# A change to a kernel

A Trainium2 kernel in raw Bass. Each change is traced through the code before it is run; then its result is given, and at the end why.

## The inputs

From the reference program:

~~~python
D_MODEL = 1024
BATCH = 1
SEQ = 512
DEPTH = 2
DA_HEADS = 4
DA_QK_DIM = 64
DA_V_DIM = 2 * DA_QK_DIM
DA_QK_WIDTH = DA_HEADS * 2 * DA_QK_DIM
DA_WIDTH = DA_HEADS * DA_V_DIM
ROPE_THETA = 500000.0
ROT_DIM = DA_QK_DIM // 4
Q_BLOCK = 128
HG_HEADS = 4
HG_K_DIM = 128
HG_V_DIM = 128
HG_K_WIDTH = HG_HEADS * HG_K_DIM
HG_V_WIDTH = HG_HEADS * HG_V_DIM
HG_CHUNK = 64
FFN_HIDDEN = -(-8 * D_MODEL // (3 * 256)) * 256
NORM_EPS = 1e-6
IN_SIZES = (DA_QK_WIDTH, DA_QK_WIDTH, DA_WIDTH,
            HG_K_WIDTH, HG_K_WIDTH, HG_K_WIDTH, HG_V_WIDTH, HG_V_WIDTH,
            D_MODEL, D_MODEL)
IN_WIDTH = sum(IN_SIZES)
D_MIX = D_MODEL
HEAD_DIM = 64
D_SC = D_MIX // 4
D_ATT = D_MIX // 2
D_CC = D_MIX // 4
N_Q_HEADS = D_ATT // HEAD_DIM
N_KV_HEADS = 2
GQA_GROUP = N_Q_HEADS // N_KV_HEADS
SC_WIDTH = 3
CC_WIDTH = 31
WINDOW = 128
BLOCK = 128
ROPE_THETA_2 = 10000.0
D_FF = 2816
LN_EPS = 1e-5
ALPHA = (2.0 * DEPTH) ** 0.25
BETA = (8.0 * DEPTH) ** -0.25
def setup_inputs(seed=0):
    out = dict(first_inputs(seed))
    for name, value in second_inputs(seed + 1).items():
        if name != "x":
            out[name + "_2"] = value
    return out
def setup_inputs(seed=0):
    import zlib
    import numpy as np
    out = dict(_drawn_inputs(seed))
    spreads = {}
    factors = {'da_norm': 4.342,
     'hg_norm': 6.102,
     'ffn_norm': 2.739,
     'attn_sink_2': 8.0,
     'cc_conv_b_2': 8.0,
     'cc_ln_g_2': 8.0,
     'cc_ln_b_2': 8.0}
    for name, (base, spread) in spreads.items():
        noise = np.random.default_rng([zlib.crc32(name.encode()), seed]).standard_normal(out[name].shape)
        drawn = base * np.exp(spread * noise) if base else spread * noise
        out[name] = __import__('jax').numpy.asarray(drawn.astype(out[name].dtype))
    for name, factor in factors.items():
        out[name] = (out[name] * factor).astype(out[name].dtype)
    return out
~~~

## The kernel

This version passes the check below. Parts that the changes do not touch are left out, as marked.

~~~python
import itertools
import math
from contextlib import ExitStack
import numpy as np
import concourse.bass as bass
from concourse import mybir
F32 = mybir.dt.float32
F32R = mybir.dt.float32r
U8 = mybir.dt.uint8
I32 = mybir.dt.int32
ALU = mybir.AluOpType
ACT = mybir.ActivationFunctionType
AXX = mybir.AxisListType.X
P = 128
D_MODEL = 1024
SEQ = 512
DEPTH = 2
KT = D_MODEL // P
FF = 2816
FT = FF // P
CHUNK = 8
DOWN_ROWS = FT - CHUNK
DOWN_ORDER = (4, 5, 6, 7, 0, 1, 2, 3)
IN_ORDER = tuple(range(KT))
# ... lines 25 to 28 left out
ALPHA = (2.0 * DEPTH) ** 0.25
# ... lines 30 to 35 left out
N_PROJ, N_AB, N_WO, N_GU, N_DOWN = 48, 8, 8, 2 * FT, FT
CH1 = N_PROJ + N_AB + N_WO + N_GU + N_DOWN
CENTRED = (0, 1, 2, 5, 3, 4, 6, 7)
# ... lines 39 to 59 left out
T2_SB, T2_SC, T2_SH, T2_Q, T2_K, T2_V, T2_CA, T2_CG = 0, 2, 4, 6, 10, 11, 12, 14
CC_TAPS = 31
IN_TILES = (12, 14, 13, 15, 6, 10, 11, 7, 8, 2, 4, 9, 3, 5, 0, 1)
N_FIRST = 7
# ... lines 64 to 72 left out
C_AN, C_FN, C_DN, C_HN, C_LBF, C_LBB, C_LAM, C_LI, C_OLI = 0, 8, 16, 20, 24, 28, 32, 36, 37
C_FIN = 38
NP1 = C_FIN + KT
C2_G = (0, 16, 32)
# ... lines 77 to 84 left out
def row(t, i):
    if isinstance(i, int):
        return t[:, i, :]
    return t[:, bass.ds(i, 1), :].rearrange("p a b -> p (a b)")
# ... lines 89 to 92 left out
def par(t, L, i):
    if isinstance(i, int):
        return t[:, L, i:i + 1]
    return t[:, L, bass.ds(i, 1)]
def cube(ap, b=P):
    return ap.rearrange("p (a b) -> p a b", b=b)
def build(nc, a_parked, a_x, a_wts, a_par1, a_par2, a_pos, a_c1, a_m1, a_c2, a_out):
    ctx = ExitStack()
    with ctx:
# ... lines 102 to 108 left out
        KB = 1024
        x_base = offset[0]
        x = place("x", [P, KT, SEQ])
        h_hi = place("h_hi", [P, KT, SEQ], F32R)
        h_lo = place("h_lo", [P, KT, SEQ], F32R)
        raw = place("raw", [P, 2, CHUNK * P])
        w_hi = place("w_hi", [P, 2, CHUNK, P], F32R)
        w_lo = place("w_lo", [P, 2, CHUNK, P], F32R)
        m_base = offset[0]
        M = place("M", [P, 48, SEQ])
        hid_hi = place("hid_hi", [P, FT, SEQ], F32R, at=m_base)
        hid_lo = place("hid_lo", [P, FT, SEQ], F32R, at=m_base + FT * 2 * KB)
# ... lines 121 to 129 left out
        par2 = place("par2", [P, 2, NP2])
        epsc = place("epsc", [P, 5])
        small = place("small", [P, 72])
# ... lines 133 to 152 left out
        rstd = tmp("rstd", 18)
        lnt = tmp("lnt", 19)
        stg = [tmp(f"stg{i}", 20 + i) for i in range(4)]
        mask_in = tmp("mask_in", 24, 2)
        squared = [tmp(f"squared{i}", 20 + i) for i in range(KT)]
        mu, mu_sq = tmp("mu", 28), tmp("mu_sq", 29)
# ... lines 159 to 181 left out
        PAD = CC_TAPS // 2
        up = tmp2("cc_padded", [P, 2, SEQ + 2 * PAD])
# ... lines 184 to 193 left out
        pT2 = [[tmp2(f"window_pT{j}{i}", [P, 3 * P]) for i in range(2)] for j in range(2)]
        cc = tmp2("cc_out", [P, 2, SEQ])
        high2 = (small[:, 0:2], small[:, 2:4])
# ... lines 197 to 202 stand in the diff
        ps += [ctx.enter_context(nc.psum_tensor(f"ps{i}", [P, SEQ], F32)) for i in range(5, 8)]
        rt = tmp("rt0", 26), tmp("rt1", 29)
        def view(t, off, *dims):
# ... lines 206 to 217 left out
        def sem(name):
            return ctx.enter_context(nc.semaphore(name))
# ... lines 220 to 226 left out
        s_wlo = sem("w_lo_ready")
        s_used = sem("chunk_used")
        s_bank = sem("bank_taken")
        s_pair = sem("pair_taken")
        s_ab = sem("ab_taken")
        s_xr = sem("x_ready")
        s_xp = sem("x_before_ln_ready")
# ... lines 234 to 247 left out
        s_musq = sem("mean_squared")
        s_mus = sem("mean_copied")
        s_xm = sem("mean_taken_by_pool")
        s_rstd = sem("rstd_ready")
        s_tg = sem("gate_scaled")
        s_silu = sem("silu_ready")
        s_hidf = sem("hidden_ready")
        s_hidh = sem("hidden_hi_ready")
        s_hidl = sem("hidden_lo_ready")
# ... lines 257 to 314 left out
        s_out = sem("output_written")
        s_xa = sem("x_scaled_by_final_norm")
# ... lines 317 to 322 stand in the diff
        q_vTp = sem("v2_transposed")
        q_vT = sem("v2_T_ready")
# ... lines 325 to 348 left out
        def layer1(L):
# ... lines 350 to 352 left out
            gu = wo + N_WO // 2
# ... lines 354 to 389 left out
        def _(eng):
# ... lines 391 to 397 left out
            def split_hi(pair, s):
                eng.wait_ge(s_raw[s], (pair + 1) * 16)
                eng.wait_ge(s_used, pair * 2 + s + 1)
                act(w_hi[:, s].rearrange("p a b -> p (a b)"), raw[:, s, :], ACT.Copy).then_inc(s_whi, 1)
# ... lines 402 to 405 left out
            def split_chunk(c):
                split_hi(c // 2, c % 2)
            def h_hi_of(version, i, k, gain):
                eng.wait_ge(s_xr, 8 * version + i + 1)
                act(h_hi[:, k, :], x[:, k, :], ACT.Copy, scale=gain(k)).then_inc(s_hhi, 1)
            def square(source, value, i, k):
                eng.wait_ge(source, value)
                act(squared[i][:], x[:, k, :], ACT.Square).then_inc(s_sq, 1)
# ... lines 414 to 420 left out
            def rstd_of(n, bank, width, eps_col):
                eng.wait_ge(s_squ, n + 1)
                act(lnt[:], bank[:], ACT.Ln, bias=epsc[:, eps_col:eps_col + 1], scale=1.0 / width)
                eng.drain()
                act(rstd[:], lnt[:], ACT.Exp, scale=-0.5).then_inc(s_rstd, 1)
            def statistics(n, pair):
# ... lines 427 to 450 stand in the diff
            eng.wait_ge(s_first, 48)
            eng.wait_ge(s_pre, 1)
            act(small[:, 16:32], small[:, 0:16], ACT.Exp).then_inc(s_sin, 1)
            split_hi(0, 0)
            split_hi(0, 1)
            eng.wait_ge(s_pre, 2)
            act(sin1[:], stg[2][:], ACT.Sin)
            act(cos1[:], stg[3][:], ACT.Sin).then_inc(s_sin, 1)
            eng.preload_act_table_set("natural_log_exp_and_others")
            eng.wait_ge(s_x, 16)
            for L in range(DEPTH):
# ... lines 462 to 469 left out
                act(small[:, 36:38], ps[6][:, 0:2], ACT.Exp).then_inc(s_lame, 1)
                def front_exp(h):
                    hh = L * HEADS + h
                    eng.wait_ge(g_zc, hh + 1)
                    act(KKs[h % 2][:], ZC[:], ACT.Exp, scale=-1.0).then_inc(g_e1, 1)
# ... lines 475 to 613 left out
                def merge(j, end):
                    for s in range(2):
# ... lines 616 to 621 left out
                        act(row(mg_hi, j * 2 + s), stg[s][:], ACT.Copy).then_inc(s_hhi, 1)
                eng.wait_ge(s_bank, L * N_PROJ + N_PROJ + 2)
# ... lines 624 to 632 left out
                g0, c0 = (C_FIN, 0) if L == DEPTH - 1 else (C_AN, L + 1)
                next_stage(2 * L + 2, p_down * 2 + DOWN_ROWS, DOWN_ORDER, lambda k: par(par1, c0, g0 + k),
                           L < DEPTH - 1)
            eng.dma_start(moves2[:], a_c2[:, 0:5 * P].rearrange("p (a b) -> p a b", b=P)).then_inc(s_const2, 16)
            eng.dma_start(band[:], a_c2[:, 5 * P:8 * P]).then_inc(s_const2, 16)
            eng.dma_start(cos2[:], a_c2[:, 8 * P:8 * P + SEQ]).then_inc(s_const2, 16)
# ... lines 639 to 658 stand in the diff
                        eng.wait_ge(s_xn, n * KT + j + 1)
                        act(x[:, k, :], x[:, k, :], ACT.Identity, scale=par(par2, L, C2_G[i] + k),
# ... lines 661 to 681 stand in the diff
                    eng.wait_ge(q_sk, L * QB + p // QB + 1)
                    if p >= 2:
# ... lines 684 to 689 left out
                def scale(p):
# ... lines 691 to 695 left out
                def copy_out(p):
# ... lines 697 to 701 left out
                    for i in range(2):
                        last = act(pT2[j][i][:, f0:f1], ps[(5, 2)[i]][:, f0:f1], ACT.Copy)
                    last.then_inc(q_pT, 1)
# ... lines 705 to 711 stand in the diff
                        eng.preload_act_table_set("natural_log_exp_and_others")
                for p in range(PAIRS + 1):
                    for n in chunks_done_before(p):
                        split_chunk(in0 + n + 2)
# ... lines 716 to 719 left out
                    if p == 0:
                        eng.wait_ge(q_vTp, L + 1)
                        act(vt2[:], ps[7][:], ACT.Copy).then_inc(q_vT, 1)
# ... lines 723 to 732 left out
                    if p == PAIRS - 1:
                        for i in range(2):
                            eng.wait_ge(q_ccx, L * 2 + i + 1)
                            act(usc[:, i, 1:1 + SEQ], cc[:, i, :], ACT.Square).then_inc(q_ccq, 1)
# ... lines 737 to 739 left out
                act(rstd[:], lnt[:], ACT.Exp, scale=-0.5).then_inc(q_ccr, 1)
                eng.preload_act_table_set("silu_and_others")
                for i in range(2):
                    eng.wait_ge(q_ccn, L * 2 + i + 1)
                    act(cc[:, i, :], cc[:, i, :], ACT.Silu, scale=par(par2, L, C2_CG + i),
                        bias=par(par2, L, C2_CLB + i))
                    eng.drain()
                    mixed_hi(6 + i, cc[:, i, :])
                eng.wait_ge(q_pv, P0 + PAIRS)
# ... lines 749 to 755 stand in the diff
        def _(eng):
            def add_squares(n, lo=1, hi=KT - 1):
                for i in range(lo, hi):
                    eng.wait_ge(s_sq, n * KT + i + 1)
                    eng.drain()
                    last = eng.tensor_tensor(squared[0][:], squared[0][:], squared[i][:], ALU.add)
# ... lines 762 to 764 left out
            for L in range(DEPTH):
                add_all_squares(2 * L)
                def cosines(h):
                    hh = L * HEADS + h
                    eng.wait_ge(s_bank, projected(L, h, T_K))
# ... lines 770 to 772 left out
                    eng.tensor_tensor(kr[:], row(M, T_K + h), cos1[:], ALU.mult).then_inc(s_rc, 1)
                cosines(0)
                for h in range(HEADS):
                    hh = L * HEADS + h
                    KK, BE = KKs[h % 2], BEs[h % 2]
                    eng.wait_ge(s_bank, projected(L, h, T_BG))
                    eng.tensor_scalar(row(M, T_BG + h), row(M, T_BG + h), GATE_FLOOR, None, ALU.max).then_inc(g_bc, 1)
# ... lines 780 to 800 left out
            eng.wait_ge(s_rstd, 5)
# ... lines 802 to 807 left out
            def layer_norm(i, L, order):
                n = 3 * L + i
                for j in range(1, 4):
                    eng.wait_ge(s_xp, n * 5 + j + 1)
                    eng.drain()
                    last = eng.tensor_tensor(sq[0][:], x[:, order[0], :] if j == 1 else sq[0][:], x[:, order[j], :],
                                             ALU.add)
                last.then_inc(s_xs, 1)
                add_squares(5 + n, 1, 6)
                eng.wait_ge(s_xc, n * KT + 6)
                eng.tensor_tensor(sq[1][:], x[:, order[4], :], x[:, order[5], :], ALU.add)
                eng.wait_ge(s_xc, n * KT + 7)
                eng.drain()
# ... lines 821 to 826 stand in the diff
                layer_norm(0, L, DOWN_ORDER)
                for t in range(QB):
# ... lines 829 to 838 left out
        def _(eng):
            tt, ts, stt = eng.tensor_tensor, eng.tensor_scalar, eng.scalar_tensor_tensor
            for s in (s_wlo, s_used, s_bank, s_pair, s_ab):
                eng.sem_inc(s, 2)
            def split_lo(pair, s):
                eng.wait_ge(s_whi, pair * 2 + s + 1)
                tt(w_lo[:, s].rearrange("p a b -> p (a b)"), raw[:, s, :],
                   w_hi[:, s].rearrange("p a b -> p (a b)").bitcast(F32), ALU.subtract).then_inc(s_wlo, 1)
            def split_chunk(c):
                split_lo(c // 2, c % 2)
            def h_lo_of(hv, i, k, gain):
                eng.wait_ge(s_hhi, 8 * hv + i + 1)
                stt(h_lo[:, k, :], x[:, k, :], gain(k), h_hi[:, k, :].bitcast(F32),
                    ALU.mult, ALU.subtract).then_inc(s_hlo, 1)
            def next_stage(c0, order, bank, hv, gain):
                for i, k in enumerate(order):
                    eng.wait_ge(s_used, c0 + i + 3)
                    tt(x[:, k, :], x[:, k, :], bank(k)[:], ALU.add).then_inc(s_xr, 1)
                    split_chunk(c0 + i + 2)
                    h_lo_of(hv, i, k, gain)
            def down_rows(pair0):
# ... lines 860 to 890 stand in the diff
            eng.wait_ge(s_first, 48)
            tt(small[:, 16:24], par1[:, 0, C_LBF:C_LBF + 8], par1[:, 1, C_LBF:C_LBF + 8], ALU.max)
            eng.drain()
            tt(small[:, 0:8], par1[:, 0, C_LBF:C_LBF + 8], small[:, 16:24], ALU.subtract)
            tt(small[:, 8:16], par1[:, 1, C_LBF:C_LBF + 8], small[:, 16:24], ALU.subtract)
            eng.drain()
            eng.sem_inc(s_pre, 1)
# ... lines 898 to 939 left out
            for L in range(DEPTH):
# ... lines 941 to 1002 left out
                def first(j, s, split=True):
# ... lines 1004 to 1060 left out
                for h in range(HEADS):
# ... lines 1062 to 1190 left out
                    tt(row(oa_lo, h), stg[0][:], row(oa_hi, h).bitcast(F32), ALU.subtract).then_inc(s_olo, 1)
# ... lines 1192 to 1198 left out
                with eng.Fori(0, N_AB // 2) as j:
                    for s in range(2):
                        n = j * 2 + s
                        eng.wait_ge(s_used, (p_ab + j) * 2 + s + 3)
                        eng.wait_ge(s_msig, L * KT + n + 1)
                        tt(stg[s][:], ps[2 * s][:], row(M, j + T_GATES[s]), ALU.mult)
                        tt(stg[2 + s][:], ps[2 * s + 1][:], row(M, j + T_GATES[2 + s]), ALU.mult).then_inc(s_ab, 1)
                        split_lo(p_ab + j + 1, s)
                        eng.drain()
                        tt(stg[s][:], stg[s][:], stg[2 + s][:], ALU.add).then_inc(s_m, 1)
                        eng.wait_ge(s_hhi, (3 * L + 1) * KT + n + 1)
                        tt(row(mg_lo, n), stg[s][:], row(mg_hi, n).bitcast(F32), ALU.subtract).then_inc(s_hlo, 1)
                next_stage(p_wo * 2, IN_ORDER, lambda k: ps[k % 2], 3 * L + 2, lambda k: par(par1, L, C_FN + k))
                gate_up(p_gu, L, 2 * L + 2)
# ... lines 1213 to 1226 stand in the diff
                    if j >= 5:
                        eng.drain()
                    eng.wait_ge(s_used, c0 + j + 3)
                    evacuate(k).then_inc(s_xp if j < 5 else s_xc, 1)
                    if j == 4:
# ... lines 1232 to 1234 left out
                        centre(0).then_inc(s_xc, 1)
                        centre(1).then_inc(s_xc, 1)
                    elif j == 5:
# ... lines 1238 to 1273 stand in the diff
                    for _ in range(n):
                        i, t = divmod(next(taps), CC_TAPS)
                        if i == 2:
# ... lines 1277 to 1282 left out
                        else:
                            eng.drain()
                            last = stt(y, shifted, w, y, ALU.mult, ALU.add)
                            if t == CC_TAPS - 1:
                                last.then_inc(q_ccb, 1)
# ... lines 1288 to 1294 stand in the diff
                    tt(usc[:, i, 1:1 + SEQ], row(M, T2_SC + i), row(M, T2_SH + i), ALU.mult)
                    eng.drain()
                    ts(ysc[:, i, :], usc[:, i, 0:SEQ], par(par2, L, i * SC_TAPS + C2_SW), None, ALU.mult)
# ... lines 1298 to 1301 left out
                def short_output(i):
                    eng.drain()
                    eng.wait_ge(s_bank, bank0 + IN_TILES.index(T2_SB + i) + 3)
                    tt(ysc[:, i, :], ysc[:, i, :], row(M, T2_SB + i), ALU.mult).then_inc(q_y, 1)
                def mixed_lo(k, src):
                    eng.wait_ge(q_mhi, L * KT + MIX_ORDER.index(k) + 1)
                    tt(mixed[:, MIXED[k][1], :], src, mixed[:, MIXED[k][0], :].bitcast(F32),
                       ALU.subtract).then_inc(q_mlo, 1)
                def rotate_k(g):
# ... lines 1311 to 1314 left out
                    tt(kk2[:, g, :], kk2[:, g, :], ktmp[:, g, :], ALU.add).then_inc(q_q, 1)
                def rotate_q(t):
# ... lines 1317 to 1320 left out
                    tt(q2[t % 2][:], q2[t % 2][:], qtmp[:], ALU.add).then_inc(q_q, 1)
                def masked_max(p):
# ... lines 1323 to 1325 left out
                    for i in range(2):
                        eng.tensor_tensor_reduce(held(scored[j][i], p % QB), sc[:, i, f0:f1], band[:, f0:f1], DA_SCALE,
                                                 -3.0e38, ALU.add, ALU.max, high2[j][:, i:i + 1])
                    eng.drain()
                    stt(bias2[j], high2[j], -1.0, sinks2[:, 2 * t:2 * t + 2], ALU.mult, ALU.min).then_inc(q_nm, 1)
# ... lines 1331 to 1337 stand in the diff
                    eng.memset(usc[:, :, a:a + 1], 0.0)
                ts(sinks2, par2[:, L, C2_SINK:C2_SINK + 8], -1.0, None, ALU.mult)
                split_chunk(in0 + 3)
# ... lines 1341 to 1356 left out
                for p in range(PAIRS + 1):
# ... lines 1358 to 1374 left out
                    if p == 15:
# ... lines 1376 to 1379 left out
                        for i in range(2):
                            stt(cc[:, i, :], ps[6][:], -1.0 / 256, cc[:, i, :], ALU.mult, ALU.add).then_inc(q_ccx, 1)
# ... lines 1382 to 1388 left out
                for i in range(2):
                    tt(cc[:, i, :], cc[:, i, :], rstd[:], ALU.mult).then_inc(q_ccn, 1)
                mixed_lo(1, ysc[:, 1, :])
                for i in range(2):
                    mixed_lo(6 + i, cc[:, i, :])
# ... lines 1394 to 1401 stand in the diff
            def three(out, s, b, hi, lo, start, stop):
                mm(out, w_hi[:, s, b, :], hi, start=start, stop=False, skip_group_check=True)
                mm(out, w_hi[:, s, b, :], lo, start=False, stop=False, skip_group_check=True)
                return mm(out, w_lo[:, s, b, :], hi, start=False, stop=stop, skip_group_check=True)
            def chunk(out, s, k0=0, n=CHUNK, b0=0, hi=h_hi, lo=h_lo):
                for k in range(n):
                    last = three(out, s, b0 + k, hi[:, k0 + k, :], lo[:, k0 + k, :], k == 0, k == n - 1)
                return last
            def first_pair(pair0, banks, split0, order, bank_free, sums, sums_after=0):
                for s in range(2):
                    eng.wait_ge(s_wlo, pair0 * 2 + s + 3)
                    bank_free(s)
                    for i, k in enumerate(order):
                        if s == 0:
                            eng.wait_ge(s_hlo, split0 + i + 1)
                        last = three(banks[s][:], s, k, h_hi[:, k, :], h_lo[:, k, :], i == 0, i == KT - 1)
# ... lines 1418 to 1448 stand in the diff
                    for s in range(2):
                        eng.wait_ge(s_wlo, pair * 2 + s + 3)
# ... lines 1451 to 1457 stand in the diff
            def down(pair0, f, centre=None):
                eng.wait_ge(s_pair, FT * (f + 1) + 1)
                def turn(j, first):
                    for s in range(2):
                        eng.wait_ge(s_wlo, (pair0 + j) * 2 + s + 3)
                        hi, lo = row(hid_hi, j * 2 + s), row(hid_lo, j * 2 + s)
                        for n in DOWN_ORDER:
                            if first and s == 0 and n == 2:
                                eng.wait_ge(s_pair, FT * (f + 1) + 2)
                            last = three(ps[n][:], s, n, hi, lo, first and s == 0, False)
                        last.then_inc(s_used, 1)
                eng.wait_ge(s_hidl, FT * (f + 1) - 2)
# ... lines 1470 to 1473 left out
                for i, n in enumerate(DOWN_ORDER):
                    s = i % 2
                    eng.wait_ge(s_wlo, pair0 * 2 + DOWN_ROWS + i + 3)
# ... lines 1477 to 1487 left out
            for L in range(DEPTH):
# ... lines 1489 to 1661 left out
                with eng.Fori(1, N_AB // 2) as j:
                    for s in range(2):
                        eng.wait_ge(s_wlo, (p_ab + j) * 2 + s + 3)
                        eng.wait_ge(s_ab, L * N_AB + j * 2 + s + 1)
                        chunk(ps[2 * s][:], s, n=4, b0=0, hi=oa_hi, lo=oa_lo)
                        chunk(ps[2 * s + 1][:], s, n=4, b0=4, hi=ob_hi, lo=ob_lo).then_inc(s_used, 1)
                merged0 = 8 * (3 * L + 1)
                for n in range(N_WO):
                    s = n % 2
                    eng.wait_ge(s_wlo, p_wo * 2 + n + 3)
# ... lines 1672 to 1679 left out
                    last.then_inc(s_used, 1)
                def wo_bank(s):
                    eng.wait_ge(s_xr, 8 * (2 * L + 1) + KT - 1 + s)
                gate_up(p_gu, L, lambda: first_pair(p_gu, ps[0:2], 8 * (3 * L + 2), IN_ORDER, wo_bank,
                                                    lambda: stats(2 * L + 1)))
                down(p_down, L)
# ... lines 1686 to 1710 stand in the diff
                    chunk(ps[n % 2][:], n % 2).then_inc(s_used, 1)
                def partner_of_q(t):
                    eng.wait_ge(s_bank, bank0 + IN_TILES.index(T2_Q + t) + 3)
                    if t >= 2:
                        eng.wait_ge(q_mlo, L * KT + t - 1)
                    mm(ps[6 + t % 2][:], moves2[:, 0, :], row(M, T2_Q + t), start=True, stop=True).then_inc(q_qsw, 1)
                def copies_of_k():
                    eng.wait_ge(s_bank, bank0 + IN_TILES.index(T2_K) + 3)
# ... lines 1719 to 1725 stand in the diff
                n = N_FIRST - 1
                eng.wait_ge(s_wlo, in0 + n + 3)
                eng.wait_ge(s_bank, bank0 + n + 1)
# ... lines 1729 to 1732 left out
                last.then_inc(s_used, 1)
                filled = itertools.count()
                def fill(steps):
                    for _ in range(steps):
# ... lines 1737 to 1739 left out
                        if k == 0:
                            eng.wait_ge(s_wlo, in0 + n + 3)
                            eng.wait_ge(s_bank, bank0 + n + 1)
                        last = three(ps[s][:], s, k, h_hi[:, k, :], h_lo[:, k, :], k == 0, k == KT - 1)
                        if k == KT - 1:
                            last.then_inc(s_used, 1)
# ... lines 1746 to 1830 left out
                for n in range(2, N_OUT2):
                    s = n % 2
                    eng.wait_ge(s_wlo, p_out * 2 + n + 3)
                    j = n - 2
                    if j < 5:
                        eng.wait_ge(s_xp, (3 * L + 1) * 5 + j + 1)
                    else:
                        eng.wait_ge(s_xc, (3 * L + 1) * KT + CENTRED.index(j) + 1)
                    out_steps(s, 0, 6)
# ... lines 1840 to 1849 stand in the diff
    ones = np.ones((P, P), np.float32)
    half = 8
# ... lines 1852 to 1888 left out
def feed_forward(w_gu, w_down):
    gu = by_output(w_gu).reshape(2, FT, P, CHUNK, P).transpose(1, 0, 2, 3, 4)
    rows = w_down.reshape(FT, P, KT, P)
    last = rows[DOWN_ROWS:].transpose(2, 1, 0, 3)[list(DOWN_ORDER)]
    return [gu.reshape(N_GU, P, CHUNK, P), rows[:DOWN_ROWS], last]
def tiles(v):
    return v.reshape(-1, P).T
def kernel(**inputs):
# ... lines 1897 to 1929 left out
    par2 = np.zeros((P, 2, NP2), np.float32)
# ... lines 1931 to 1954 left out
~~~

## The check

Each version is built for the chip and then run in the instruction-level simulator with its race detector on. The run must end, and the outputs must be finite and agree with the reference within bounds. A version can fail by a data race, a semaphore race, a deadlock, NaN or inf, wrong values, a read of memory that it has not written, or a refusal by the build. The simulator fills memory that was never written with NaN and refuses most reads of bytes that still belong to an earlier tile.

## Change 1, to the kernel above

~~~diff
--- before.py
+++ after.py
@@ -197,6 +197,7 @@
         bias2 = (small[:, 4:6], small[:, 6:8])
         sums2 = (small[:, 8:10], small[:, 10:12])
         sinks2 = small[:, 16:24]
+        folded_sums = small[:, 24:26]
         ps = [ctx.enter_context(nc.psum_tensor(f"ps{i}", [P, SEQ], F32)) for i in range(3)]
         sc = ctx.enter_context(nc.psum_tensor("sc", [P, 2, SEQ], F32))
         ps += [sc[:, 0, :], sc[:, 1, :]]
@@ -317,6 +318,11 @@
         s_mu = sem("feature_sums_ready")
         s_xc = sem("x_centered")
         s_xn = sem("x_normalized")
+        s_fhi = sem("centred_hi_ready")
+        s_flo = sem("centred_lo_ready")
+        s_fold = sem("centred_tile_used")
+        s_fst = sem("gain_and_bias_sums_ready")
+        s_fg = sem("centred_gate_scaled")
         q_sk = sem("sink_columns_written")
         q_y = sem("sc_output_ready")
         q_ksw = sem("k_copies_ready")
@@ -427,24 +433,26 @@
                 split_hi(pair + 1, 0)
                 rstd_of(n, ps[7], D_MODEL, 0)
                 split_hi(pair + 1, 1)
-            def gate_up(pair0, f, scaled):
-                def turn(j, split_done=False):
+            def gate_up(pair0, f, scaled, folded=None):
+                def turn(j, splits=(0, 1), folded=None):
                     for t in range(2):
                         pair = pair0 + j * 2 + t
                         n = f * FT + j * 2 + t
-                        if t == 1 or not split_done:
-                            split_hi(pair + 1, 0)
-                            split_hi(pair + 1, 1)
+                        for s in splits if t == 0 else (0, 1):
+                            split_hi(pair + 1, s)
                         if scaled:
                             eng.wait_ge(s_tg, n + 1)
                             act(stg[t][:], stg[t][:], ACT.Silu).then_inc(s_silu, 1)
+                        elif folded is not None and t == 0:
+                            eng.wait_ge(s_fg, folded + 1)
+                            act(stg[0][:], stg[0][:], ACT.Silu, bias=folded_sums[:, 1:2]).then_inc(s_silu, 1)
                         else:
                             eng.wait_ge(s_used, pair * 2 + 3)
                             act(stg[t][:], ps[2 * t][:], ACT.Silu).then_inc(s_silu, 1)
                         eng.wait_ge(s_hidf, n + 1)
                         act(row(hid_hi, j * 2 + t), stg[t][:], ACT.Copy).then_inc(s_hidh, 1)
                 eng.preload_act_table_set("silu_and_others")
-                turn(0, split_done=scaled)
+                turn(0, splits=() if scaled else (0, 1) if folded is None else (1,), folded=folded)
                 with eng.Fori(1, FT // 2) as j:
                     turn(j)
                 eng.preload_act_table_set("natural_log_exp_and_others")
@@ -639,20 +647,26 @@
             eng.dma_start(sin2[:], a_c2[:, 8 * P + SEQ:8 * P + 2 * SEQ]).then_inc(s_const2, 16)
             def layer_norm(i, L, c0, order):
                 n = 3 * L + i
-                squares = 0
-                for j in range(KT):
+                to_matmul = n < 3 * DEPTH - 1
+                def centred(q):
+                    k = order[CENTRED[q]]
+                    square(s_xc, n * KT + q + 1, q, k)
+                    if to_matmul:
+                        act(h_hi[:, k, :], x[:, k, :], ACT.Copy, scale=par(par2, L, C2_G[i] + k)).then_inc(s_fhi, 1)
+                for j in range(KT - 1):
                     split_chunk(c0 + j + 2)
-                    while squares < {4: 3, 5: 6, 6: 7, 7: 8}.get(j, 0):
-                        square(s_xc, n * KT + squares + 1, squares, order[CENTRED[squares]])
-                        squares += 1
+                    for q in {4: range(3), 5: range(3, 6), 6: (6,)}.get(j, ()):
+                        centred(q)
+                centred(7)
+                split_chunk(c0 + 9)
                 eng.wait_ge(s_mu, n + 1)
-                act(mu_sq[:], ps[5][:], ACT.Square, scale=1.0 / D_MODEL).then_inc(s_musq, 1)
                 act(mu[:], ps[5][:], ACT.Copy, scale=1.0 / D_MODEL).then_inc(s_mus, 1)
+                eng.drain()
+                act(mu_sq[:], mu[:], ACT.Square).then_inc(s_musq, 1)
                 eng.wait_ge(s_var, n + 1)
                 act(lnt[:], lnt[:], ACT.Ln, bias=epsc[:, 4:5])
                 eng.drain()
-                act(rstd[:], lnt[:], ACT.Exp, scale=-0.5).then_inc(s_rstd, 1)
-                to_matmul = n < 3 * DEPTH - 1
+                act(ps[4][:], lnt[:], ACT.Exp, scale=-0.5).then_inc(s_rstd, 1)
                 for j in range(KT + 1):
                     if j < KT:
                         k = order[j]
@@ -661,21 +675,30 @@
                             bias=par(par2, L, C2_B[i] + k)).then_inc(s_xr, 1)
                     if j and to_matmul:
                         k = order[j - 1]
+                        q = CENTRED.index(j - 1)
+                        if q < KT - 1:
+                            eng.wait_ge(s_fold, n * (KT - 1) + q + 1)
+                        else:
+                            eng.wait_ge(s_used, c0 + KT + 3)
                         eng.wait_ge(s_xr, 8 * (V2 + n) + j)
                         act(h_hi[:, k, :], x[:, k, :], ACT.Copy).then_inc(s_hhi, 1)
+                    if j == 2 and to_matmul:
+                        split_chunk(c0 + KT + 2)
             eng.wait_ge(s_const, 96)
             for L in range(DEPTH):
                 p_gu1, p_down1, p_in, p_out, p_gu2, p_down2 = layer2(L)
                 if L == 0:
                     statistics(4, p_gu1)
-                gate_up(p_gu1, 2 + 2 * L, L == 0)
+                gate_up(p_gu1, 2 + 2 * L, L == 0, 1 if L else None)
                 split_pairs(p_down1, DOWN_ROWS // 2)
                 layer_norm(0, L, p_down1 * 2 + DOWN_ROWS, DOWN_ORDER)
                 in0, bank0, P0 = p_in * 2, BANK2 + L * N_IN2, L * PAIRS
                 def take(n):
                     func = ACT.Sigmoid if n in SIGMOID_CHUNKS else ACT.Copy
                     eng.wait_ge(s_used, in0 + n + 3)
-                    act(row(M, IN_TILES[n]), ps[n % 2][:], func).then_inc(s_bank, 1)
+                    if n == 1:
+                        eng.wait_ge(s_bank, bank0 + 3)
+                    act(row(M, IN_TILES[n]), ps[2 if n == 2 else n % 2][:], func).then_inc(s_bank, 1)
                 def exps(p):
                     j, qb = p % 2, p % QB
                     eng.wait_ge(q_nm, P0 + p + 1)
@@ -705,7 +728,7 @@
                 def mixed_hi(k, src):
                     act(mixed[:, MIXED[k][0], :], src, ACT.Copy).then_inc(q_mhi, 1)
                 eng.preload_act_table_set("sigmoid_and_others")
-                for n in range(N_FIRST):
+                for n in range(1, N_FIRST):
                     split_chunk(in0 + n + 2)
                     take(n)
                     if n == SIGMOID_CHUNKS[-1]:
@@ -749,7 +772,7 @@
                 mixed_hi(5, ps[7][:])
                 eng.preload_act_table_set("natural_log_exp_and_others")
                 layer_norm(1, L, p_out * 2, IN_ORDER)
-                gate_up(p_gu2, 3 + 2 * L, False)
+                gate_up(p_gu2, 3 + 2 * L, False, 2 * L)
                 split_pairs(p_down2, DOWN_ROWS // 2)
                 layer_norm(2, L, p_down2 * 2 + DOWN_ROWS, DOWN_ORDER)
         @block.gpsimd
@@ -821,6 +844,8 @@
                 eng.tensor_tensor(sq[1][:], sq[1][:], x[:, order[6], :], ALU.add).then_inc(s_q, 1)
                 add_squares(5 + n, 6, 7).then_inc(s_sqp, 1)
                 eng.wait_ge(s_mus, n + 1)
+                if n < 3 * DEPTH - 1:
+                    eng.wait_ge(s_flo, n * KT + KT)
                 for j in range(2, KT):
                     eng.tensor_tensor(x[:, order[j], :], x[:, order[j], :], mu[:], ALU.subtract).then_inc(s_xm, 1)
             for L in range(DEPTH):
@@ -860,31 +885,36 @@
                 with eng.Fori(0, DOWN_ROWS // 2) as j:
                     for s in range(2):
                         split_lo(pair0 + j + 1, s)
-            def gate_up(pair0, f, n_rstd=None):
+            def gate_up(pair0, f, n_rstd=None, folded=False):
                 scaled = n_rstd is not None
-                with eng.Fori(0, FT // 2) as j:
-                    for t in range(2):
-                        pair = pair0 + j * 2 + t
-                        n = f * FT + j * 2 + t
-                        split_lo(pair + 1, 0)
-                        split_lo(pair + 1, 1)
-                        eng.wait_ge(s_used, pair * 2 + 4)
-                        up = ps[2 * t + 1][:]
-                        if scaled:
-                            eng.wait_ge(s_rstd, n_rstd)
-                            tt(stg[t][:], ps[2 * t][:], rstd[:], ALU.mult).then_inc(s_tg, 1)
-                            tt(stg[2 + t][:], ps[2 * t + 1][:], rstd[:], ALU.mult).then_inc(s_pair, 1)
-                            up = stg[2 + t][:]
-                            eng.drain()
-                        eng.wait_ge(s_silu, n + 1)
-                        done = tt(stg[t][:], stg[t][:], up, ALU.mult)
-                        done.then_inc(s_hidf, 1)
-                        if not scaled:
-                            eng.drain()
-                            eng.sem_inc(s_pair, 1)
-                        eng.wait_ge(s_hidh, n + 1)
-                        tt(row(hid_lo, j * 2 + t), stg[t][:], row(hid_hi, j * 2 + t).bitcast(F32),
-                           ALU.subtract).then_inc(s_hidl, 1)
+                def turn(j, t, splits=(0, 1)):
+                    pair = pair0 + j * 2 + t
+                    n = f * FT + j * 2 + t
+                    for s in splits:
+                        split_lo(pair + 1, s)
+                    eng.wait_ge(s_used, pair * 2 + 4)
+                    up = ps[2 * t + 1][:]
+                    if scaled:
+                        eng.wait_ge(s_rstd, n_rstd)
+                        tt(stg[t][:], ps[2 * t][:], rstd[:], ALU.mult).then_inc(s_tg, 1)
+                        tt(stg[2 + t][:], ps[2 * t + 1][:], rstd[:], ALU.mult).then_inc(s_pair, 1)
+                        up = stg[2 + t][:]
+                        eng.drain()
+                    eng.wait_ge(s_silu, n + 1)
+                    done = tt(stg[t][:], stg[t][:], up, ALU.mult)
+                    done.then_inc(s_hidf, 1)
+                    if not scaled:
+                        eng.drain()
+                        eng.sem_inc(s_pair, 1)
+                    eng.wait_ge(s_hidh, n + 1)
+                    tt(row(hid_lo, j * 2 + t), stg[t][:], row(hid_hi, j * 2 + t).bitcast(F32),
+                       ALU.subtract).then_inc(s_hidl, 1)
+                if folded:
+                    turn(0, 0, splits=(1,))
+                    turn(0, 1)
+                with eng.Fori(1 if folded else 0, FT // 2) as j:
+                    turn(j, 0)
+                    turn(j, 1)
             def x_lo(hv, i, k):
                 eng.wait_ge(s_hhi, 8 * hv + i + 1)
                 tt(h_lo[:, k, :], x[:, k, :], h_hi[:, k, :].bitcast(F32), ALU.subtract).then_inc(s_hlo, 1)
@@ -1213,14 +1243,29 @@
                 down_rows(p_down)
                 g0, c0 = (C_FIN, 0) if L == DEPTH - 1 else (C_AN, L + 1)
                 next_stage(p_down * 2 + DOWN_ROWS, DOWN_ORDER, lambda k: ps[k], 3 * L + 3, lambda k: par(par1, c0, g0 + k))
-            def layer_norm(i, L, c0, order, evacuate, hv):
+            def layer_norm(i, L, c0, order, evacuate, hv, folded_to=None, folded_done=None):
                 n = 3 * L + i
+                to_matmul = folded_to is not None
                 def centre(j):
                     k = order[j]
                     return stt(x[:, k, :], ps[4][:], -1.0 / (4 * P), x[:, k, :], ALU.mult, ALU.add)
+                def centred_lo(q):
+                    if to_matmul:
+                        k = order[CENTRED[q]]
+                        eng.wait_ge(s_fhi, n * KT + q + 1)
+                        stt(h_lo[:, k, :], x[:, k, :], par(par2, L, C2_G[i] + k), h_hi[:, k, :].bitcast(F32), ALU.mult,
+                            ALU.subtract).then_inc(s_flo, 1)
                 def take_mean(j):
                     k = order[j]
-                    tt(x[:, k, :], x[:, k, :], mu[:], ALU.subtract)
+                    stt(x[:, k, :], ps[5][:], -1.0 / D_MODEL, x[:, k, :], ALU.mult, ALU.add)
+                def take_folded():
+                    eng.wait_ge(s_fst, n + 1)
+                    eng.tensor_copy(folded_sums, ps[6][:, 0:2])
+                    eng.wait_ge(s_used, c0 + KT + 3)
+                    eng.drain()
+                    stt(folded_to, mu[:], folded_sums[:, 0:1], ps[0][:], ALU.mult, ALU.subtract)
+                    eng.drain()
+                    stt(folded_to, folded_to, -1.0, ps[4][:], ALU.mult, ALU.mult).then_inc(folded_done, 1)
                 for j, k in enumerate(order):
                     if j == 0 and n == 0:
                         eng.wait_ge(s_xa, KT)
@@ -1238,36 +1283,52 @@
                         centre(6)
                         centre(3).then_inc(s_xc, 1)
                         centre(4).then_inc(s_xc, 1)
-                    split_chunk(c0 + j + 2)
+                    if j < KT - 1:
+                        split_chunk(c0 + j + 2)
                     if j == 4:
                         centre(2).then_inc(s_xc, 1)
+                        centred_lo(0)
+                        centred_lo(1)
                     elif j == 5:
                         centre(7)
+                        centred_lo(2)
+                        centred_lo(3)
+                        centred_lo(4)
+                    elif j == 6:
+                        centred_lo(5)
+                        centred_lo(6)
+                eng.drain()
+                centred_lo(7)
+                eng.wait_ge(s_mus, n + 1)
+                take_mean(0)
+                take_mean(1)
                 eng.wait_ge(s_musq, n + 1)
                 eng.wait_ge(s_squ, 6 + n)
                 stt(lnt[:], ps[7][:], 1.0 / D_MODEL, mu_sq[:], ALU.mult, ALU.subtract).then_inc(s_var, 1)
-                eng.wait_ge(s_mus, n + 1)
-                take_mean(0)
-                take_mean(1)
+                split_chunk(c0 + 9)
                 eng.drain()
                 eng.wait_ge(s_rstd, 6 + n)
-                to_matmul = n < 3 * DEPTH - 1
                 for j in range(KT + 2):
                     if j < KT:
                         k = order[j]
                         if j >= 2:
                             eng.wait_ge(s_xm, n * 6 + j - 1)
-                        tt(x[:, k, :], x[:, k, :], rstd[:], ALU.mult).then_inc(s_xn, 1)
+                        tt(x[:, k, :], x[:, k, :], ps[4][:], ALU.mult).then_inc(s_xn, 1)
                     if j >= 2 and to_matmul:
                         x_lo(hv, j - 2, order[j - 2])
-            def feed_forward(i, L, gu, dn, hv, f, n_rstd=None):
-                gate_up(gu, f, n_rstd)
+                    if j == 3 and to_matmul:
+                        split_chunk(c0 + KT + 2)
+                    if j == 6 and to_matmul:
+                        take_folded()
+            def feed_forward(i, L, gu, dn, hv, f, n_rstd, folded_to, folded_done):
+                gate_up(gu, f, n_rstd, n_rstd is None)
                 down_rows(dn)
                 layer_norm(i, L, dn * 2 + DOWN_ROWS, DOWN_ORDER,
-                           lambda k: stt(x[:, k, :], ps[k][:], 0.5 / ALPHA, x[:, k, :], ALU.mult, ALU.add), hv)
+                           lambda k: stt(x[:, k, :], ps[k][:], 0.5 / ALPHA, x[:, k, :], ALU.mult, ALU.add), hv,
+                           folded_to, folded_done)
             for L in range(DEPTH):
                 p_gu1, p_down1, p_in, p_out, p_gu2, p_down2 = layer2(L)
-                feed_forward(0, L, p_gu1, p_down1, 7 + 3 * L, 2 + 2 * L, None if L else 5)
+                feed_forward(0, L, p_gu1, p_down1, 7 + 3 * L, 2 + 2 * L, None if L else 5, row(M, T2_CA), s_bank)
                 in0, bank0, P0 = p_in * 2, BANK2 + L * N_IN2, L * PAIRS
                 taps = itertools.count()
                 def convolve(n):
@@ -1288,7 +1349,10 @@
                 def gated(i):
                     eng.wait_ge(s_bank, bank0 + 2 * i + 4)
                     eng.drain()
-                    tt(up[:, i, PAD:PAD + SEQ], row(M, T2_CA + i), row(M, T2_CG + i), ALU.mult)
+                    if i == 0:
+                        stt(up[:, 0, PAD:PAD + SEQ], row(M, T2_CA), folded_sums[:, 1:2], row(M, T2_CG), ALU.add, ALU.mult)
+                    else:
+                        tt(up[:, i, PAD:PAD + SEQ], row(M, T2_CA + i), row(M, T2_CG + i), ALU.mult)
                     eng.drain()
                 def short_input(i):
                     eng.wait_ge(s_bank, bank0 + IN_TILES.index(T2_SH + i) + 3)
@@ -1331,7 +1395,6 @@
                 def inverses(p):
                     eng.wait_ge(q_p, 2 * (P0 + p + 1))
                     eng.reciprocal(sums2[p % 2], sums2[p % 2]).then_inc(q_rc, 1)
-                split_chunk(in0 + 2)
                 for a, b in ((0, PAD), (PAD + SEQ, SEQ + 2 * PAD)):
                     eng.memset(up[:, :, a:b], 0.0)
                 for a in (0, SEQ + 1):
@@ -1394,8 +1457,12 @@
                 mixed_lo(5, ps[7][:])
                 assert next(taps) >= 2 * CC_TAPS
                 layer_norm(1, L, p_out * 2, IN_ORDER,
-                           lambda k: stt(x[:, k, :], ps[k % 2][:], 1.0 / ALPHA, x[:, k, :], ALU.mult, ALU.add), 8 + 3 * L)
-                feed_forward(2, L, p_gu2, p_down2, 9 + 3 * L, 3 + 2 * L)
+                           lambda k: stt(x[:, k, :], ps[k % 2][:], 1.0 / ALPHA, x[:, k, :], ALU.mult, ALU.add), 8 + 3 * L,
+                           stg[0][:], s_fg)
+                if L < DEPTH - 1:
+                    feed_forward(2, L, p_gu2, p_down2, 9 + 3 * L, 3 + 2 * L, None, stg[0][:], s_fg)
+                else:
+                    feed_forward(2, L, p_gu2, p_down2, 9 + 3 * L, 3 + 2 * L, None, None, None)
         @block.tensor
         def _(eng):
             mm = eng.matmul
@@ -1418,31 +1485,26 @@
                     last.then_inc(s_used, 1)
                     if s == sums_after:
                         sums()
-            def paced_pair(pair0, banks, split0, order):
-                for i in range(KT + 2):
-                    for s, j in ((0, i), (1, i - 2)):
+            def paced(c, banks, split0, order, lag):
+                for i in range(KT + lag):
+                    for d, j in ((0, i), (1, i - lag)):
                         if not 0 <= j < KT:
                             continue
+                        s = (c + d) % 2
                         if j == 0:
-                            eng.wait_ge(s_wlo, pair0 * 2 + s + 3)
-                        if s == 0:
+                            eng.wait_ge(s_wlo, c + d + 3)
+                        if d == 0:
                             eng.wait_ge(s_hlo, split0 + j + 1)
                         k = order[j]
-                        last = three(banks[s][:], s, k, h_hi[:, k, :], h_lo[:, k, :], j == 0, j == KT - 1)
+                        last = three(banks[d][:], s, k, h_hi[:, k, :], h_lo[:, k, :], j == 0, j == KT - 1)
                         if j == KT - 1:
                             last.then_inc(s_used, 1)
-            def plain(pair0, n_pairs, taken0, j0=0):
-                with eng.Fori(j0, n_pairs) as j:
-                    for s in range(2):
-                        eng.wait_ge(s_wlo, (pair0 + j) * 2 + s + 3)
-                        eng.wait_ge(s_bank, taken0 + j * 2 + s + 1)
-                        chunk(ps[s][:], s).then_inc(s_used, 1)
             def stats(n):
                 eng.wait_ge(s_sqp, n + 1)
                 mm(ps[7][:], ones[:], squared[0][:], start=True, stop=False)
                 eng.wait_ge(s_sq, n * KT + KT)
                 mm(ps[7][:], ones[:], squared[KT - 1][:], start=False, stop=True).then_inc(s_squ, 1)
-            def gate_up(pair0, f, first):
+            def gate_up(pair0, f, first, folded=False):
                 def turn(j, t):
                     pair = pair0 + j * 2 + t
                     eng.wait_ge(s_pair, f * FT + j * 2 + t + 1)
@@ -1451,7 +1513,11 @@
                         chunk(ps[2 * t + s][:], s).then_inc(s_used, 1)
                 eng.wait_ge(s_pair, f * FT + 1)
                 first()
-                turn(0, 1)
+                if folded:
+                    eng.wait_ge(s_wlo, pair0 * 2 + 6)
+                    chunk(ps[3][:], 1).then_inc(s_used, 1)
+                else:
+                    turn(0, 1)
                 with eng.Fori(1, FT // 2) as j:
                     turn(j, 0)
                     turn(j, 1)
@@ -1686,25 +1752,56 @@
             def centre_sum(n):
                 eng.wait_ge(s_xs, n + 1)
                 mm(ps[4][:], ones[:], sq[0][:], start=True, stop=True).then_inc(s_cs, 1)
-            def layer_norm(i, L, last_tile):
-                n = 3 * L + i
+            def sums(n, last_tile):
                 eng.wait_ge(s_q, n + 1)
                 mm(ps[5][:], ones[:], sq[1][:], start=True, stop=False)
                 eng.wait_ge(s_xc, n * KT + KT)
                 mm(ps[5][:], ones[:], x[:, last_tile, :], start=False, stop=True).then_inc(s_mu, 1)
                 stats(5 + n)
+            def folded_chunk(i, L, c, order, bank_free):
+                n = 3 * L + i
+                def step(q):
+                    k = order[CENTRED[q]]
+                    eng.wait_ge(s_flo, n * KT + q + 1)
+                    last = three(ps[0][:], 0, k, h_hi[:, k, :], h_lo[:, k, :], q == 0, q == KT - 1)
+                    last.then_inc(s_fold if q < KT - 1 else s_used, 1)
+                eng.wait_ge(s_wlo, c + 3)
+                bank_free()
+                step(0)
+                step(1)
+                sums(n, order[-1])
+                for q in range(2, KT - 1):
+                    step(q)
+                for k in range(KT):
+                    gain_and_bias = par2[:, L, C2_G[i] + k:C2_G[i] + k + 9:8]
+                    mm(ps[6][:, 0:2], w_hi[:, 0, k, :].bitcast(F32), gain_and_bias, start=(k == 0), stop=False)
+                    last = mm(ps[6][:, 0:2], w_lo[:, 0, k, :].bitcast(F32), gain_and_bias, start=False, stop=(k == KT - 1))
+                last.then_inc(s_fst, 1)
+                step(KT - 1)
+            def after_down(i, L, c):
+                folded_chunk(i, L, c, DOWN_ORDER, lambda: eng.wait_ge(s_xp, (3 * L + i) * 5 + 5))
             def down_bank(s):
                 eng.wait_ge(s_xr, 8 * 2 * DEPTH + 5 + s)
             for L in range(DEPTH):
                 p_gu1, p_down1, p_in, p_out, p_gu2, p_down2 = layer2(L)
                 h1 = 8 * (6 + 3 * L)
-                gate_up(p_gu1, 2 + 2 * L, (lambda: paced_pair(p_gu1, ps[0:2], h1, DOWN_ORDER)) if L else
-                        (lambda: first_pair(p_gu1, ps[0:2], h1, DOWN_ORDER, down_bank, lambda: stats(4))))
+                def folded_gate_up(i, l, pair0, h, f, order):
+                    if order is DOWN_ORDER:
+                        after_down(i, l, pair0 * 2)
+                    else:
+                        folded_chunk(i, l, pair0 * 2, order, lambda: eng.wait_ge(s_xc, (3 * l + i) * KT + 7))
+                    eng.wait_ge(s_pair, f * FT + 2)
+                    paced(pair0 * 2 + 1, ps[1:3], h, order, 3)
+                if L:
+                    gate_up(p_gu1, 2 + 2 * L, lambda: folded_gate_up(2, L - 1, p_gu1, h1, 2 + 2 * L, DOWN_ORDER), True)
+                else:
+                    gate_up(p_gu1, 2 + 2 * L,
+                            lambda: first_pair(p_gu1, ps[0:2], h1, DOWN_ORDER, down_bank, lambda: stats(4)))
                 down(p_down1, 2 + 2 * L, lambda: centre_sum(3 * L))
-                layer_norm(0, L, DOWN_ORDER[-1])
                 in0, bank0, P0 = p_in * 2, BANK2 + L * N_IN2, L * PAIRS
                 eng.wait_ge(s_bank, bank0 + 2)
-                paced_pair(p_in, ps[0:2], h1 + 8, DOWN_ORDER)
+                after_down(0, L, in0)
+                paced(in0 + 1, ps[1:3], h1 + 8, DOWN_ORDER, 3)
                 def in_chunk(n):
                     eng.wait_ge(s_wlo, in0 + n + 3)
                     eng.wait_ge(s_bank, bank0 + n + 1)
@@ -1719,7 +1816,7 @@
                     for g in range(2):
                         mm(ps[(2, 3)[g]][:], moves2[:, 1 + g, :], M[:, T2_K, :], start=True, stop=True)
                         mm(ps[(5, 4)[g]][:], moves2[:, 3 + g, :], M[:, T2_K, :], start=True, stop=True).then_inc(q_ksw, 1)
-                for n in range(2, N_FIRST - 1):
+                for n in range(3, N_FIRST - 1):
                     in_chunk(n)
                 eng.wait_ge(s_const2, 64)
                 partner_of_q(0)
@@ -1840,10 +1937,10 @@
                     if n == 4:
                         centre_sum(3 * L + 1)
                     out_steps(s, 6, 8)
-                layer_norm(1, L, KT - 1)
-                gate_up(p_gu2, 3 + 2 * L, lambda: paced_pair(p_gu2, ps[0:2], h1 + 16, IN_ORDER))
+                gate_up(p_gu2, 3 + 2 * L, lambda: folded_gate_up(1, L, p_gu2, h1 + 16, 3 + 2 * L, IN_ORDER), True)
                 down(p_down2, 3 + 2 * L, lambda: centre_sum(3 * L + 2))
-                layer_norm(2, L, DOWN_ORDER[-1])
+                if L == DEPTH - 1:
+                    sums(3 * L + 2, DOWN_ORDER[-1])
 def constants():
     p = np.arange(P)
     ident = np.eye(P, dtype=np.float32)
~~~

### Trace

1. Hunks in order.
 - `folded_sums = small[:, 24:26]`.
 - Semaphores `s_fhi`, `s_flo`, `s_fold`, `s_fst`, `s_fg`.
 - Scalar `gate_up`: `splits`, plus a folded Silu with bias.
 - Scalar `layer_norm`: writes centred `h_hi`, takes `mu_sq` from `mu`, puts rstd in `ps[4]`, waits before the final `h_hi`, splits chunk c0+10.
 - `take`: starts at n=1, and n=2 reads `ps[2]`.
 - Gpsimd: waits on `s_flo` before subtracting the mean.
 - Vector: `gate_up` peeled, `centred_lo`, `take_folded`, later splits, `gated(0)` adds a bias; `split_chunk(in0 + 2)` goes.
 - Tensor: `paced` with lag 3, `plain` removed, `folded_chunk`, `sums`, `in_chunk` starts at 3.

2. Algebra. `ps[0]` holds W·(g·xc). `ps[6]` column 0 is W·g and column 1 is W·b, since the slice `k:k+9:8` gives G+k and G+k+8; C2_G = (0, 16, 32) leaves eight columns for B after each G. `take_folded` forms mu·Wg − ps0, then times −1 times rstd: rstd·(Wxg − mu·Wg). The bias Wb arrives in Silu's `bias` or in `gated(0)`'s `ALU.add`. Tile 0 is T2_CA with func Copy, so deferring its bias is right. The values agree.

3. Chunk counts. `split_hi` for chunk c waits `s_used` ≥ c+1, with 2 preloaded. Before, j=0..7 split c0+2..c0+9. Now j=0..6 gives c0+2..c0+8, then c0+9, then c0+10 in the final loop. Consumers then start at chunk 3 of the stage (`splits=(1,)`) or at in0+3 (`range(1, N_FIRST)`, n+2=3); vector drops `split_chunk(in0 + 2)` and keeps `split_chunk(in0 + 3)`. Nothing is split twice or missed. For n=5 the set stays c0+2..c0+9.

4. Can the centring handshake deadlock? Vector j=4: evacuate, centre 0 and 1, split c0+6, centre 2, `centred_lo(0)`. Scalar j=4 splits c0+6, then q=0..2 waits `s_xc` 1..3, all already issued. j=5: `s_xc` 4 from the evacuation, 5 and 6 from centre 3 and 4, before split c0+7; scalar q=3..5 follows its split. j=6: evacuation gives 7, then the split of c0+8, then q=6. The eighth comes from evacuation 7, and scalar's `centred(7)` precedes its c0+9 split. In LN1 chunk 7 of the output projection needs the c0+7 split, which needs only scalar q≤2, available. No cycle.

5. Tensor side of the fold. `step(0)` needs `s_wlo` ≥ c+3, where c = c0+8 is split by vector at j=6. `sums` needs `s_q` and `s_xc` 8, neither depending on later tensor work. Scalar's wait `s_used` ≥ c0+KT+3 (chunk c0+8 finished) needs `step(7)`, fed by `centred_lo(7)`, which vector issues before waiting `s_mus`. Tensor's `paced` first tile waits `s_hlo`; its lagged chunk starts at i=3 after hlo 3, while vector splits c0+10 at j=3 with no need of `paced`. That closes too.

6. Is `h_hi` overwritten while the fold still reads it? Tile order[j−1] was consumed at q = `CENTRED.index(j-1)`; for j−1=3, q=4, so the wait is n·7+5. q=7 uses `s_used`. `h_lo` is rewritten only after `s_hhi`, itself after that wait. The increment sits on the third matmul, which is the last read of hi and lo.

7. Readers of x. Gpsimd subtracts in place on order[2..7] after `s_flo` n·8+8, so scalar's and vector's reads are finished. The matmul on `x[:, last_tile, :]` precedes `s_mu`, hence `s_mus`. Vector's `take_mean` on 0 and 1 also follows `s_mus`.

8. PSUM. The Trainium skill says two engines on one bank and quadrant collide, reads against reads included. `ps[5]`: scalar reads it once, with `s_mus` on that read; vector reads after, and `mu_sq` now comes from SBUF. `ps[4]`: scalar writes rstd after `s_var`, which follows every centre. Its next tensor writer, `copies_of_k`, comes after `paced` and all eight `s_hlo`, later than vector's last read at j=7. `ps[0]`: for DOWN_ORDER k=0 is evacuated at j=4, matching `s_xp` +5; for IN_ORDER tile 6 is the seventh `s_xc`, matching +7. `ps[1]` and `ps[2]` are written after `s_flo` 8. `ps[6]` is read after `s_fst`.

9. Is `ps[0]` reused before `take_folded` reads it? In the gate the next writer is `turn(1, 0)`, waiting `s_pair` f·FT+3, one above the f·FT+2 that preceding work gives; vector raises it after the fold. In the input stage chunk 4 waits bank0+5, which includes vector's own tile-0 increment. Chunk 3 on `ps[1]` waits bank0+4: tiles 0 and 1 taken.

10. In the input stage `s_bank` now has two incrementers. Scalar's n=1 waits bank0+3 before adding, and vector adds only after the fold, which tensor began after bank0+2. The order is total. `s_fg`: LN1 of L=0 gives 1, LN2 gives 2, LN1 of L=1 gives 3; waits are `folded + 1` = 1, 2, 3. These match.

11. Peeled gate. Chunks: 0→`ps[0]`, 1→`ps[1]`, 2→`ps[2]`, 3→`ps[3]` slot 1, waiting pair0·2+6. Vector's first operation splits chunk 3 once scalar sees chunk 1 used. Scalar's t=1 splits wait chunks 2 and 3, available by then.

12. Scratch and operands. `stg[0]` is slot 20, also `squared[0]`; vector writes it after `s_squ`, so the statistics matmul is done. M row 12 overlaps `hid_hi` row 12, whose reads precede the `s_used` wait. Each `stt` has at most one PSUM tensor input. Column 24 of `small` lies outside the layer-2 columns shown; the earlier Exp into 16:32 is in the prologue. `par2` reaches tensor through scalar's `s_const` wait, `s_fhi`, then `s_flo`. Same-engine dependences in `take_folded` have drains. The `ps[6]` matmuls take both operands as fp32, and both weight halves are in slot 0, read before `step(7)` frees it.

13. Unseen: where `mixed` lies relative to `h_hi` and `h_lo`, now written during LN1's output projection, and whether a left-out line calls `plain`. Neither can be decided from printed lines.

14. No fault emerged. The riskiest access is the in-place final write of `h_hi` over the centred tile, closed by `eng.wait_ge(s_fold, n * (KT - 1) + q + 1)`. The version is expected to pass, with the placement of `mixed` the main remaining uncertainty.

Verdict before the run: it passes the check (chance of passing: 82 in 100).

### Result

The version passed the check.

## Why change 1 passed

A near version failed with a data race:

~~~text
PsumBankConflict: PSUM bank conflict (core 0): Activation READ(ps5) and the earlier DVE READ(ps5) both use PSUM bank 5, partitions 0-31, and nothing orders them: the earlier instruction is DVE instruction #1448 and engine Activation is only synchronized with DVE instructions through #1445.
[cut]
~~~

From that version to this one:

~~~diff
--- before.py
+++ after.py
@@ -661,6 +661,7 @@
                 split_chunk(c0 + 9)
                 eng.wait_ge(s_mu, n + 1)
-                act(mu_sq[:], ps[5][:], ACT.Square, scale=1.0 / D_MODEL).then_inc(s_musq, 1)
                 act(mu[:], ps[5][:], ACT.Copy, scale=1.0 / D_MODEL).then_inc(s_mus, 1)
+                eng.drain()
+                act(mu_sq[:], mu[:], ACT.Square).then_inc(s_musq, 1)
                 eng.wait_ge(s_var, n + 1)
                 act(lnt[:], lnt[:], ACT.Ln, bias=epsc[:, 4:5])
@@ -689,5 +690,5 @@
                 if L == 0:
                     statistics(4, p_gu1)
-                gate_up(p_gu1, 2 + 2 * L, L == 0, 3 * L - 1 if L else None)
+                gate_up(p_gu1, 2 + 2 * L, L == 0, 1 if L else None)
                 split_pairs(p_down1, DOWN_ROWS // 2)
                 layer_norm(0, L, p_down1 * 2 + DOWN_ROWS, DOWN_ORDER)
@@ -772,5 +773,5 @@
                 eng.preload_act_table_set("natural_log_exp_and_others")
                 layer_norm(1, L, p_out * 2, IN_ORDER)
-                gate_up(p_gu2, 3 + 2 * L, False, 3 * L + 1)
+                gate_up(p_gu2, 3 + 2 * L, False, 2 * L)
                 split_pairs(p_down2, DOWN_ROWS // 2)
                 layer_norm(2, L, p_down2 * 2 + DOWN_ROWS, DOWN_ORDER)
@@ -1299,5 +1300,5 @@
                 eng.drain()
                 centred_lo(7)
-                eng.wait_ge(s_mu, n + 1)
+                eng.wait_ge(s_mus, n + 1)
                 take_mean(0)
                 take_mean(1)
~~~

The place the message names is `ps[5]`, the bank of feature sums, which now has two readers. Scalar reads it in `act(mu[:], ps[5][:], ACT.Copy, ...)`, and vector's `take_mean` now takes the mean from it directly.

The Trainium skill's PSUM page decides the case: two engines must not use one bank and quadrant at once, reads against reads included. The message applies the same rule.

The near version let vector go at `eng.wait_ge(s_mu, n + 1)`, which shows only that the matmul is done. Scalar waited on the same count and read the bank twice, in the Square and in the Copy. Nothing ordered the two engines, hence `Activation READ(ps5)` against `DVE READ(ps5)`. The message does not say which of the two scalar reads it was.

In the passing version scalar reads the bank once, and that read carries `.then_inc(s_mus, 1)`. `mu_sq` comes from `mu` in SBUF after a drain, and vector waits `eng.wait_ge(s_mus, n + 1)`. Without the moved Square, the increment would still have to cover the later of two reads.

The diff also mends a second fault, which the message does not report. The near version passed `3 * L + 1` and `3 * L - 1` as `folded`, so its second gate of layer 0 waited for `s_fg` to reach 2 when only the first fold into a gate had raised it. By the code that wait could not end, since the next fold comes after that gate.

The kernel before the change had only scalar reading `ps[5]` here: its `take_mean` used `mu[:]`. A collision of this kind would harm a chip too, by that page; not run.

The trace in hindsight. The forecast was right. Step 8 covers the reported race: scalar reads `ps[5]` once with `s_mus` on that read, and vector reads after. Step 10 covers the `s_fg` counts.

Step 5 is false in "starts at i=3 after hlo 3". In `paced` at i=3, the d=0 entry with j=3 runs first and waits `split0 + 4`, so the lagged chunk starts after four. The closure stands, since vector splits c0+10 without waiting on `paced`.

Three smaller statements are loose. In step 4 "all already issued" is too strong: the third `s_xc` comes from `centre(2)`, after vector's split of c0+6, which itself waits for scalar's split; no cycle follows. In step 6 the third matmul reads hi only; lo is last read by the second, which precedes it in tensor order. In step 8 `copies_of_k` is the next tensor writer of `ps[4]` only in the input stage; after a fold into a gate it is `down`, whose first bank is 4.

Step 13 left `mixed` and any remaining call of `plain` open, on left-out lines. The pass settles both for the build and the simulator. Step 12 rested partly on the prologue for columns 24 and 25 of `small`; the run met no fault there.

To carry over. When a change makes a second engine read a PSUM bank directly, check that one engine's wait follows the other engine's last read of that bank and not merely the matmul that filled it.
